# A change to a kernel

A Trainium2 kernel in raw Bass. Each change is traced through the code before it is run; then its result is given, and at the end why.

## The inputs

From the reference program:

~~~python
D_MODEL = 1024
BATCH = 1
SEQ = 512
DEPTH = 1
DEC_BATCH = 8
DEC_SEQ = 8
PAST_LEN = 2048
PAGE_SIZE = 128
HEAD_DIM = 64
SCALE = HEAD_DIM ** -0.5
BLOCK = 128
STEPS = 128
POOL_WINDOWS = (2, 4, 8, 16)
POOL_GROUPS = len(POOL_WINDOWS)
POOL_CH = 128
POOL_WIDTH = POOL_GROUPS * POOL_CH
POOL_OUT = D_MODEL // POOL_GROUPS
POOL_STATE = max(POOL_WINDOWS) - 1
DIL_GROUPS = ((STEPS * 1, 1), (STEPS * 4, 4), (STEPS * 16, 16))
N_DIL = len(DIL_GROUPS)
DIL_HEADS = 4
DIL_WIDTH = N_DIL * DIL_HEADS * HEAD_DIM
DIL_OUT = DIL_HEADS * HEAD_DIM
SWA_WINDOW = STEPS
SWA_HEADS = 8
SWA_KV_HEADS = 2
SWA_GROUP = SWA_HEADS // SWA_KV_HEADS
N_BUCKETS = 32
MAX_DISTANCE = 2048
N_ATTN_HEADS = N_DIL * DIL_HEADS + SWA_HEADS
N_EXPERTS = 64
TOP_K = 8
EXPERT_FF = 256
SHARED_FF = 256
ROUTED_SCALE = 2.5
MOE_BLOCK = 128
EPS = 1e-6
IN_WIDTH = sum(IN_SPLITS)
kernel_name = 'hybrid_pool_dilated_swa_moe_step'
~~~

The reference program's inputs, by name, type and shape:

~~~text
x_prompt: float32 [1, 512, 1024]
x_sample: float32 [8, 8, 1024]
cache_b1: float32 [1, 8, 128, 2, 4, 64]
cache_b2: float32 [1, 8, 512, 2, 4, 64]
cache_b3: float32 [1, 8, 2048, 2, 4, 64]
cache_c: float32 [1, 8, 128, 2, 2, 64]
state_pool: float32 [1, 8, 15, 512]
c_prompt: float32 [1, 1024]
c_sample: float32 [8, 1024]
rel_bias: float32 [32, 20]
w_ada: float32 [1, 1024, 6144]
b_ada: float32 [1, 6144]
g_pre_mix: float32 [1, 1024]
g_post_mix: float32 [1, 1024]
g_pre_ffn: float32 [1, 1024]
g_post_ffn: float32 [1, 1024]
w_in: float32 [1, 1024, 6656]
pool_w: float32 [1, 4, 128, 256]
pool_scale: float32 [1, 1024]
w_b_up: float32 [1, 256, 1024]
w_c_up: float32 [1, 512, 1024]
sinks: float32 [1, 8]
w_out: float32 [1, 1024, 1024]
w_router: float32 [1, 1024, 64]
router_bias: float32 [1, 64]
we_gate: float32 [1, 64, 1024, 256]
we_up: float32 [1, 64, 1024, 256]
we_down: float32 [1, 64, 256, 1024]
ws_gate: float32 [1, 1024, 256]
ws_up: float32 [1, 1024, 256]
ws_down: float32 [1, 256, 1024]
~~~

## The kernel

This version passes the check below. Parts that the changes do not touch are left out, as marked.

~~~python
from contextlib import ExitStack
import numpy as np
import concourse.bass as bass
from concourse import mybir
F32 = mybir.dt.float32
I32 = mybir.dt.int32
U32 = mybir.dt.uint32
ACT = mybir.ActivationFunctionType
ALU = mybir.AluOpType
AX = mybir.AxisListType.X
P = 128
D = 1024
KD = D // P
SEQ = 512
NB, NT = 8, 8
NS = NB * NT
TOK = SEQ + NS
PT_ = SEQ // P
TILES = PT_ + 1
HD = 64
SCALE = HD ** -0.5
POOLW = (2, 4, 8, 16)
PSTATE = 15
GATE0 = 3584
NE, TOPK, FF = 64, 8, 256
RSCALE = 2.5
EPS = 1e-6
MASK = -1e30
NBLK = (TOK * TOPK + NE * (P - 1)) // P // 2 * 2 + 2
CACHE = (128, 512, 2048)
BINS = 33
GW = 384
NK = 136
SK = P + NS
def parts(t):
    return P if t < PT_ else NS
def toks(t):
    return slice(t * P, t * P + parts(t))
def plan():
    fills = []
    ring = {"set": list(range(8)), "n": 0}
    def fill(key, who, bank=None):
        if bank is None:
            bank = ring["set"][ring["n"] % len(ring["set"])]
            ring["n"] += 1
        fills.append((key, who, bank))
    fill(("gtab", 0), "D")
    fill(("gtab", 1), "D")
    fill(("gtab", 2), "D")
    for n in range(7):
        fill(("stab", n), "A")
    fill(("cT",), "D")
    for g in range(4):
        fill(("ada", g), "D")
    for t in range(TILES):
        for h in range(2):
            fill(("hT", t, h), "AD"[h])
            if t < 4:
                fill(("ada", 4 + 2 * t + h), "D")
    fill(("state",), "D")
    for c in range(4):
        for h in range(2):
# ... lines 63 to 91 left out
        for key in after_unit(s - LAGO):
# ... lines 93 to 149 left out
UNITS = ([(k, t, p) for k in (1, 2) for t in range(4) for p in range(2)]
         + [(0, t, p) for t in range(4) for p in range(2)]
         + [("C", t, p) for t in range(4) for p in range(4)])
LAGT, LAGO = 2, 3
NKF = 54
COMBINE_AT = 27
def heads(unit):
    kind, _, p = unit
    return [2 * p, 2 * p + 1] if kind == "C" else [p, p + 2]
def key_blocks(unit):
    kind, t, _ = unit
    if kind in (1, 2):
        return [(t, 0)]
    return ([(t - 1, 0)] if t else []) + [(t, P)]
def head_cols(unit):
    return P if unit[0] in (1, 2) else 2 * P
def after_unit(u):
    if u < 0 or u >= len(UNITS):
        return []
    out = []
    kind, t, p = UNITS[u]
    if kind == "C" and p == 3:
        out.append(("ocT", t))
    if u == COMBINE_AT + 3:
        out += [("bT", t) for t in range(PT_)]
    return out
def key_fills():
    blocks = [("C", b, 0, 0) for b in range(NB)]
    blocks += [(0, b, 0, p) for b in range(NB) for p in range(2)]
    blocks += [(1, b, r, p) for b in range(NB) for r in range(4) for p in range(2)]
    blocks += [(2, b, r, p) for b in range(NB) for r in range(8) for p in range(2)]
    return [blocks[4 * n:4 * n + 4] for n in range(NKF)]
# ... lines 182 to 186 left out
        for key in [("c0", 0), ("c1", 0), ("c1", 1)] + [("c2", q) for q in range(4)]:
# ... lines 188 to 194 left out
SLOT = 4096
A_HT = 4 * SLOT
A_QT = A_HT + KD * TOK
A_KT = A_QT + 10 * TOK
A_KTM = A_KT + 7 * TOK
A_VTM = A_KTM + TILES * 896
A_ZT = A_VTM + TILES * 896
A_BT = A_ZT + 4 * TOK
A_OCT = A_BT + 2 * TOK
A_SC = A_OCT + 4 * TOK
ARENA = 52480
UE = 16 + SEQ + NB * (PSTATE + NT)
def consts():
    def bucket(d):
        n = np.asarray(d, np.int64)
        log = np.log(np.maximum(n, 1) / 16) / np.log(2048 / 16)
        return np.where(n < 16, n, np.minimum(16 + (log * 16).astype(np.int64), 31))
# ... lines 212 to 247 left out
def build(nc, x_prompt, x_sample, cache_b1, cache_b2, cache_b3, cache_c, state_pool, c_prompt, c_sample,
# ... lines 249 to 252 left out
    PLAN = plan()
    INDEX = {key: n for n, (key, _, _) in enumerate(PLAN)}
    RANK = {}
    for n, (key, who, _) in enumerate(PLAN):
        RANK[key] = sum(1 for k in PLAN[:n] if k[1] == who)
    LOADS = loads()
    KEYS = key_fills()
    caches = (cache_b1, cache_b2, cache_b3)
    outs_p, outs_s = (b1_p, b2_p, b3_p), (b1_s, b2_s, b3_s)
    with ExitStack() as ctx:
        def sem(name):
            return ctx.enter_context(nc.semaphore(name))
        def sb(name, shape, dt=F32):
            return ctx.enter_context(nc.sbuf_tensor(name, shape, dt))
        arena = sb("arena", [P, ARENA])
        def at(off, *dims):
            n = int(np.prod(dims))
            v = arena[:, off:off + n]
            if len(dims) == 2:
                v = v.rearrange("p (a b) -> p a b", b=dims[1])
            if len(dims) == 3:
                v = v.rearrange("p (a b c) -> p a b c", b=dims[1], c=dims[2])
            return v
# ... lines 276 to 295 left out
        psb = [ctx.enter_context(nc.psum_tensor(f"bank{n}", [P, 512], F32))[:, :] for n in range(8)]
# ... lines 297 to 300 left out
        toep = nc.dram_tensor("toep", [20, P, GW], F32, kind="Internal").ap()
        sbias = nc.dram_tensor("sbias", [20, NT, NK], F32, kind="Internal").ap()
        mods = nc.dram_tensor("mods", [9, 6, D], F32, kind="Internal").ap()
        fold = nc.dram_tensor("fold", [2, SEQ, 264], F32, kind="Internal").ap()
        h2rows = nc.dram_tensor("h2rows", [TOK, D], F32, kind="Internal").ap()
        yacc = nc.dram_tensor("yacc", [TOK + P, D], F32, kind="Internal").ap()
        slot = [at(n * SLOT, SLOT) for n in range(4)]
        hT = at(A_HT, KD, TOK)
# ... lines 309 to 316 left out
        xall = at(A_QT, TILES, D)
        hbuf = at(A_KT, 2, D)
        modb = at(A_KTM, 4, D)
        ada = at(A_VTM, 6 * D)
        gains = at(A_VTM + 6 * D, 4 * D)
        crow = at(A_VTM + 10 * D, 2 * D)
        junk = at(A_VTM + 12 * D, D)
        cT = at(A_VTM + 13 * D, KD, 9)
        relT = at(A_VTM + 13 * D + 80, 20)
        oh_top = at(0, 3 * GW)
        oh_smp = at(3 * GW, 3 * NT * NK)
        gtab = at(SLOT + 512, 3 * GW)
        stab = at(SLOT + 512 + 3 * GW, 3 * NT * NK)
        ping = at(A_SC, 2, UE)
        uS = at(A_SC + 2 * UE, 4, NS)
        staterow = at(A_SC + 2 * UE + 4 * NS, 512)
# ... lines 333 to 360 left out
        A_SG = 18432
# ... lines 362 to 365 left out
        A_M = A_H2 + 14848
# ... lines 367 to 370 left out
        A_R = A_M + 9 * D
# ... lines 372 to 404 left out
        fills_done = sem("fills_done")
# ... lines 406 to 408 left out
        consts_in, x_in, crow_in, gains_in, badd_in = (sem(n) for n in
                                                       ("consts_in", "x_in", "crow_in", "gains_in", "badd_in"))
        onehots_in = sem("onehots_in")
        c_exp, c_silu = sem("c_exp"), sem("c_silu")
        tables_out, mods_out, modb_in = sem("tables_out"), sem("mods_out"), sem("modb_in")
# ... lines 414 to 432 left out
        moe_in, rexp_ready, masks_ready, onehot_ready = (sem(n) for n in (
            "moe_in", "rexp_ready", "masks_ready", "onehot_ready"))
        sexpg, sact_ready = sem("shared_exp"), sem("shared_act")
        ohs_ready, tables_ready, bexp_ready = sem("ohs_ready"), sem("tables_ready"), sem("bexp_ready")
        copies_out = sem("copies_out")
# ... lines 438 to 449 left out
        def wait_fill(eng, key):
            eng.wait_ge(fills_done, INDEX[key] + 1)
            return psb[PLAN[INDEX[key]][2]]
        def wait_emptied(eng, key):
            eng.wait_ge(emptied[PLAN[INDEX[key]][1]], RANK[key] + 1)
        def bank_for(pe, key):
            n = INDEX[key]
            bank = PLAN[n][2]
            for m in range(n - 1, -1, -1):
                if PLAN[m][2] == bank:
                    wait_emptied(pe, PLAN[m][0])
                    break
            return psb[bank]
        def slot_of(key):
            return next(s for k, s in LOADS if k == key)
        def pieces(key):
            n = {"ada": 1, "in": 1, "wc": 1, "gate": 3, "wout": 1, "wsgu": 2, "wsd": 2}.get(key[0])
            if n is None:
                n = {"c0": 16, "c1": 4, "c2": 2}[key[1]]
            return n
        def slot_total(key):
            s = slot_of(key)
            total = 0
            for k, q in LOADS:
                if q == s:
                    total += 16 * pieces(k)
                if k == key:
                    return total
        def wait_load(eng, key):
            eng.wait_ge(slot_in[slot_of(key)], slot_total(key))
            return slot[slot_of(key)]
        LAST = {("ada", g): ("ada", g) for g in range(12)}
# ... lines 482 to 490 left out
        LAST.update({("wout", h): ("mix", TILES - 1, h) for h in range(2)})
        vals_used = sem("vals_used")
        VORD = [("c0", 0), ("c1", 0), ("c1", 1), ("c2", 0), ("c2", 1), ("c2", 2), ("c2", 3)]
        U_OUTS = 1 + NB
        COPIES = 5 * NB
        KV_OUTS = 2 * (4 * 2 + 2 + NB * 4)
        gather_ticks = sem("gather_ticks")
# ... lines 498 to 504 left out
        def _(sp):
            def load(key):
# ... lines 507 to 513 left out
                if before is not None:
                    if before[0] == "V" and before != ("V", "c2", 3):
                        sp.wait_ge(vals_used, VORD.index(before[1:]) + 1)
                    else:
                        sp.wait_ge(fills_done, INDEX[LAST[before]] + 1)
                elif s == 0:
                    sp.wait_ge(fills_done, INDEX[("stab", 6)] + 1)
                elif s == 1:
                    sp.wait_ge(tables_out, 16 * 8)
                elif s == 2:
                    sp.wait_ge(tables_out, 16 * 8)
                to, done = slot[s], slot_in[s]
                if key[0] == "ada":
                    g = key[1]
# ... lines 528 to 535 left out
                elif key[0] in "KV":
                    kv = "KV".index(key[0])
                    if key[1] == "c0":
                        for b in range(NB):
                            sp.dma_start(to[:, 128 * b:128 * b + 128],
                                         cache_c[0, b, :, kv, :, :].rearrange("i h d -> i (h d)")).then_inc(done, 16)
                            sp.dma_start(to[:, 1024 + 256 * b:1280 + 256 * b],
                                         cache_b1[0, b, :, kv, :, :].rearrange("i h d -> i (h d)")).then_inc(done, 16)
                    elif key[1] == "c1":
                        for b in range(4):
# ... lines 546 to 569 left out
                    sp.dma_start(to[:, 0:2048], ws_down[0].rearrange("(p k) n -> p (k n)", k=2)).then_inc(done, 16)
                    sp.dma_start(to[:, 2048:2560].rearrange("p (k n) -> p k n", k=KD),
                                 w_router[0].rearrange("(p k) n -> p k n", k=KD)).then_inc(done, 16)
            sp.dma_start(ident[:], const[:, 0:P]).then_inc(consts_in, 16)
            sp.dma_start(misc[:], const[:, 3 * P:4 * P]).then_inc(consts_in, 16)
            sp.dma_start(recip[:], const[:, 4 * P:4 * P + 64].rearrange("p (g n) -> p g n", g=4)
                         ).then_inc(consts_in, 16)
            sp.dma_start(crow[0:1, 0:D], c_prompt[:, :]).then_inc(crow_in, 16)
            sp.dma_start(crow[1:9, 0:D], c_sample[:, :]).then_inc(crow_in, 16)
            sp.dma_start(oh_top[0:BINS, :], onehot_top).then_inc(onehots_in, 16)
            sp.dma_start(oh_smp[0:BINS, :], onehot_smp).then_inc(onehots_in, 16)
            sp.dma_start(relT[0:32, :], rel_bias).then_inc(onehots_in, 16)
            sp.dma_start(xall[:, 0:PT_, :], x_prompt[0].rearrange("(t p) d -> p t d", p=P)).then_inc(x_in, 16)
            sp.dma_start(xall[0:NS, PT_, :], x_sample.rearrange("b t d -> (b t) d")).then_inc(x_in, 16)
            sp.dma_start(ada[0:9, :], b_ada.broadcast_to([9, 6 * D])).then_inc(badd_in, 16)
            for n, g in enumerate((g_pre_mix, g_post_mix, g_pre_ffn, g_post_ffn)):
                sp.dma_start(gains[0:9, n * D:(n + 1) * D], g.broadcast_to([9, D])).then_inc(gains_in, 16)
            sp.dma_start(sinkb[:], sinks.broadcast_to([P, 8])).then_inc(gains_in, 16)
            for b in range(2):
                sp.dma_start(sinkr[64 * b:64 * b + 64, :],
                             bass.AP(tensor=sinks.tensor, offset=sinks.offset, ap=[[1, 8], [0, 8], [1, 1]])
                             ).then_inc(gains_in, 16)
            sp.dma_start(pscale[:], pool_scale[0].rearrange("(m p) -> p m", p=P), allow_slow_non_contiguous=True).then_inc(gains_in, 16)
            wait_emptied(sp, ("gtab", 2))
            for n, h0, h1 in ((0, 0, 4), (1, 4, 8), (2, 8, 12), (0, 12, 20)):
                sp.dma_start(toep[h0:h1], gtab[h0:h1, n * GW:(n + 1) * GW].unsqueeze(1).broadcast_to(
                    [h1 - h0, P, GW])).then_inc(tables_out, 16)
            wait_emptied(sp, ("stab", 6))
            for n, h0, h1 in ((0, 0, 4), (1, 4, 8), (2, 8, 12), (0, 12, 20)):
                sp.dma_start(sbias[h0:h1].rearrange("h t k -> h (t k)"),
                             stab[h0:h1, n * NT * NK:(n + 1) * NT * NK]).then_inc(tables_out, 16)
            for g in range(4):
                load(("ada", g))
            sp.wait_ge(mods_rows, 1)
            sp.dma_start(mods[:, 0:2, :], ada[0:9, 0:2 * D].rearrange("p (a b) -> p a b", b=D)).then_inc(mods_out, 16)
            sp.wait_ge(mods_out, 16)
            def spread(to, rows, done):
                for n, q in enumerate(rows):
                    sp.dma_start(to[:, 2 * n, :], mods[0:1, q, :].broadcast_to([P, D])).then_inc(done, 16)
                    for b in range(NB):
                        sp.dma_start(to[NT * b:NT * b + NT, 2 * n + 1, :],
                                     mods[1 + b:2 + b, q, :].broadcast_to([NT, D])).then_inc(done, 16)
            spread(modb, (1, 0), modb_in)
            for g in range(4, 12):
                load(("ada", g))
            sp.dma_start(staterow[0:NB * PSTATE, :], state_pool[0].rearrange("b t c -> (b t) c")).then_inc(state_in, 16)
            for g in range(4):
                load(("in", g))
            sp.wait_ge(mods_rows, 2)
            sp.dma_start(mods[:, 2:6, :], ada[0:9, 2 * D:6 * D].rearrange("p (a b) -> p a b", b=D)).then_inc(mods_out, 16)
            for g in range(4, 7):
                load(("in", g))
            wait_emptied(sp, ("uout", 1))
            sp.dma_start(pool_p[0, 0], uouts[0:PSTATE, 0, :]).then_inc(u_out, 16)
            for b in range(NB):
                sp.dma_start(pool_s[0, b, PSTATE - NT:PSTATE, :], uouts[NT * b:NT * b + NT, 1, :]).then_inc(u_out, 16)
            sp.wait_ge(z_ready, 1)
            sp.wait_ge(u_out, 16 * U_OUTS)
            for n in range(8):
                for j in range(2 if n < 2 or n > 3 else 4):
                    if n < 2:
                        h, off, w, pos = n + 2 * j, 127, 256, 256 * j
# ... lines 632 to 638 left out
            for t in range(TILES):
# ... lines 640 to 643 left out
                for kv, src in ((0, kTM), (1, vTM)):
# ... lines 645 to 653 left out
                    if t == PT_:
                        for b in range(NB):
                            for g in range(3):
                                n = CACHE[g]
                                sp.dma_start(outs_s[g][0, b, n - NT:n, kv, :, :].rearrange("t h d -> t (h d)"),
                                             src[NT * b:NT * b + NT, t, 256 * g:256 * g + 256]).then_inc(kv_out, 16)
                            sp.dma_start(c_s[0, b, P - NT:P, kv, :, :].rearrange("t h d -> t (h d)"),
                                         src[NT * b:NT * b + NT, t, 768:896]).then_inc(kv_out, 16)
# ... lines 662 to 730 left out
            sp.wait_ge(d_done, 2 * n_pairs + 2)
            sp.dma_start(g2mod[:, 0, :], mods[0:1, 5, :].broadcast_to([P, D])).then_inc(g2_in, 16)
            for b in range(NB):
                sp.dma_start(g2mod[NT * b:NT * b + NT, 1, :],
                             mods[1 + b:2 + b, 5, :].broadcast_to([NT, D])).then_inc(g2_in, 16)
            for j in range(2):
                sp.wait_ge(y_out[j], 16 * n_pairs)
# ... lines 738 to 741 left out
            for t in range(TILES):
# ... lines 743 to 745 left out
                else:
                    sp.dma_start(y_s.rearrange("b t d -> (b t) d"), x1[0:NS, t, :]).then_inc(kv_out, 16)
            sp.wait_ge(kv_out, 16 * (KV_OUTS + TILES))
            sp.wait_ge(u_out, 16 * U_OUTS)
            sp.wait_ge(copies_out, 16 * COPIES)
        @block.gpsimd
        def _(pool):
            steps = [0]
            def link(ins):
                steps[0] += 1
                ins.then_inc(pool_step, 1)
                pool.wait_ge(pool_step, steps[0])
            for b in range(NB):
                for c, o, n in ((cache_b3, b3_s, CACHE[2]), (cache_b2, b2_s, CACHE[1]),
                                (cache_b1, b1_s, CACHE[0]), (cache_c, c_s, P)):
                    pool.dma_start(o[0, b, 0:n - NT].rearrange("i v h d -> i (v h d)"),
                                   c[0, b, NT:n].rearrange("i v h d -> i (v h d)")).then_inc(copies_out, 16)
                pool.dma_start(pool_s[0, b, 0:PSTATE - NT, :], state_pool[0, b, NT:PSTATE, :]).then_inc(copies_out, 16)
            for t in range(TILES):
                n = parts(t)
                s = t // PT_
# ... lines 767 to 804 left out
                    link(last)
                else:
                    last.then_inc(z_ready, 1)
            for t in range(TILES):
                n = parts(t)
                s = t // PT_
                pool.wait_ge(hA_ready, TILES + t + 1)
# ... lines 812 to 846 left out
        def _(act):
            steps = [0]
            def link(ins):
                steps[0] += 1
                ins.then_inc(act_step, 1)
                act.wait_ge(act_step, steps[0])
            def empty(key, out, pick=lambda b: b):
                bank = wait_fill(act, key)
                act.activation(out, pick(bank), ACT.Copy).then_inc(emptied["A"], 1)
            for n in range(7):
                w = min(480, 3 * NT * NK - 480 * n)
                empty(("stab", n), stab[0:20, 480 * n:480 * n + w], lambda b: b[0:20, 0:w])
            act.wait_ge(crow_in, 32)
            act.activation(crow[0:9, D:2 * D], crow[0:9, 0:D], ACT.Exp, scale=-1.0).then_inc(c_exp, 1)
            def norm_stats(n, src, junk_to):
                for t in range(TILES):
                    r = parts(t)
                    if t:
                        act.wait_ge(ssq_ready, TILES * n + t)
                    act.activation(junk_to[0:r, :], src[0:r, t, :], ACT.Square,
                                   accum_out=stat[0:r, n, t:t + 1]).then_inc(ssq_ready, 1)
                act.wait_ge(ms_ready, n + 1)
                act.activation(stat[:, n, :], stat[:, n, :], ACT.Sqrt).then_inc(root_ready, 1)
            act.wait_ge(x_in, 32)
            act.wait_ge(ubuf_ready, 1)
            norm_stats(0, xall, junk)
            def scaled_rows(first, n, src, hb, keys):
                act.wait_ge(rn_ready, n + 1)
                for t in range(TILES + 1):
                    if t < TILES:
                        r = parts(t)
                        if t >= 2:
                            wait_fill(act, (keys, t - 2, 1))
                            if first:
                                act.wait_ge(h2_out, 16 * (t - 1))
                        act.activation(hb[0:r, t % 2, :], src[0:r, t, :], ACT.Copy,
                                       scale=stat[0:r, n, t:t + 1]).then_inc(xn_ready, 1)
                    if t >= 1:
                        u = t - 1
                        r = parts(u)
                        empty((keys, u, 0), (h2T if first else hT)[:, 0:4, toks(u)],
                              lambda b: b[:, 0:4 * r].rearrange("p (k n) -> p k n", k=4))
# ... lines 889 to 915 left out
            act.wait_ge(z_ready, 1)
            empty(("uout", 0), uouts[0:PSTATE, 0, :], lambda b: b[0:PSTATE, :])
            empty(("uout", 1), uouts[0:NS, 1, :], lambda b: b[0:NS, :])
            for m in range(0, 7, 2):
                empty(("kT", m), kT[:, m, 0:SEQ])
            for s in range(len(UNITS) + LAGO):
                u = s - LAGT
# ... lines 923 to 1000 left out
            def shared_rest(t):
                r = parts(t)
                empty(("saT", t), saT[:, :, 0:r], lambda b: b[:, 0:2 * r].rearrange("p (k n) -> p k n", k=2))
                for h in range(2):
                    empty(("sy", t, h), ysh[0:r, t, 512 * h:512 * h + 512], lambda b: b[0:r, :])
# ... lines 1006 to 1041 left out
        def _(dve):
            steps = [0]
            def link(ins):
                steps[0] += 1
                ins.then_inc(dve_step, 1)
                dve.wait_ge(dve_step, steps[0])
            def empty(key, out, pick=lambda b: b):
                bank = wait_fill(dve, key)
                dve.tensor_copy(out, pick(bank)).then_inc(emptied["D"], 1)
            dve.memset(relT[32:33, :], MASK).then_inc(onehot_ready, 1)
            dve.memset(stat[:], 1.0).then_inc(ubuf_ready, 1)
            for n in range(3):
                empty(("gtab", n), gtab[0:20, n * GW:(n + 1) * GW], lambda b: b[0:20, 0:GW])
            dve.wait_ge(c_exp, 1)
            ce = crow[0:9, D:2 * D]
            link(dve.tensor_scalar(ce, ce, 1.0, None, ALU.add))
            link(dve.reciprocal(ce, ce))
            dve.tensor_tensor(crow[0:9, 0:D], crow[0:9, 0:D], ce, ALU.mult).then_inc(c_silu, 1)
            empty(("cT",), cT, lambda b: b[:, 0:P].rearrange("p (k n) -> p k n", k=KD)[:, :, 0:9])
            dve.wait_ge(gains_in, 16 * 8)
            link(dve.tensor_scalar(sinkb[:], sinkb[:], -1.0, None, ALU.mult))
            dve.wait_ge(badd_in, 16)
            def ada_group(g):
                bank = wait_fill(dve, ("ada", g))
                v = ada[0:9, 512 * g:512 * g + 512]
                dve.tensor_tensor(v, bank[0:9, :], v, ALU.add).then_inc(emptied["D"], 1)
            def ada_row(q, gain, plus, mark):
                v = ada[0:9, q * D:(q + 1) * D]
                wait_emptied(dve, ("ada", 2 * q + 1))
                ins = dve.scalar_tensor_tensor(v, v, plus, gains[0:9, gain * D:(gain + 1) * D], ALU.add, ALU.mult)
                if mark:
                    ins.then_inc(mods_rows, 1)
            for g in range(4):
                ada_group(g)
            ada_row(1, 0, 1.0, True)
            def norm_root(n, count):
                dve.wait_ge(ssq_ready, TILES * (n + 1))
                dve.tensor_scalar(stat[:, n, :], stat[:, n, :], 1.0 / D, EPS, ALU.mult, ALU.add).then_inc(ms_ready, 1)
                dve.wait_ge(root_ready, n + 1)
                dve.reciprocal(stat[:, n, :], stat[:, n, :]).then_inc(rn_ready, 1)
            norm_root(0, 0)
            for t in range(TILES):
                r, s = parts(t), t // PT_
                if t == 0:
# ... lines 1086 to 1090 left out
                    u = t - 1
                    w = parts(u)
                    empty(("hT", u, 1), hT[:, 4:8, toks(u)], lambda b: b[:, 0:4 * w].rearrange("p (k n) -> p k n", k=4))
                if t >= 1:
                    ada_group(4 + 2 * (t - 1))
                    ada_group(5 + 2 * (t - 1))
            empty(("hT", PT_, 1), hT[:, 4:8, SEQ:TOK], lambda b: b[:, 0:4 * NS].rearrange("p (k n) -> p k n", k=4))
            ada_row(2, 1, 0.0, False)
            ada_row(4, 2, 1.0, False)
# ... lines 1100 to 1108 left out
            for c in range(4):
# ... lines 1110 to 1112 left out
                dve.tensor_copy(uS[:, c, :], new)
                dve.tensor_copy(us[:, c, :, PSTATE:], new.rearrange("p (b t) -> p b t", b=NB)).then_inc(emptied["D"], 1)
            for c in range(6):
                empty(("q", c, 1), qT[:, c, 288:TOK], lambda b: b[:, 0:288])
# ... lines 1117 to 1131 left out
                bank = wait_fill(dve, ("kvc", t))
                dve.tensor_copy(kTM[:, t, 768:896], bank[:, 0:128])
                dve.tensor_copy(vTM[:, t, 768:896], bank[:, 128:256]).then_inc(emptied["D"], 1)
            for m in (1, 3, 5):
                empty(("kT", m), kT[:, m, 0:SEQ])
            empty(("kTs",), kT[:, :, SEQ:TOK], lambda b: b[:, 0:7 * NS].rearrange("p (m n) -> p m n", m=7))
            def outputs(u):
# ... lines 1139 to 1194 left out
                    def view(x):
                        return x.rearrange("p (h c) -> p h c", h=2)[:, :, lo:]
# ... lines 1197 to 1296 left out
                    dve.tensor_tensor(msum[:, 1, :], bank[:, 0:288], gs[:, 1, :], ALU.mult).then_inc(emptied["D"], 1)
                    bank = wait_fill(dve, ("oc", m, h))
                    dve.tensor_tensor(msum[:, 2, :], bank[:, 0:288], gs[:, 2, :], ALU.mult).then_inc(emptied["D"], 1)
# ... lines 1300 to 1303 left out
            for h in range(2):
                for t in (1, 3):
                    empty(("mix", t, h), mixed[:, t, 512 * h:512 * h + 512])
            norm_root(1, 0)
            dve.wait_ge(rn_ready, 2)
            dve.wait_ge(gmod_in, 16 * 9)
            dve.wait_ge(xres_in, 32)
            for t in range(TILES):
                r, s = parts(t), t // PT_
                link(dve.scalar_tensor_tensor(mixed[0:r, t, :], mixed[0:r, t, :], stat[0:r, 1, t:t + 1],
                                              gmod[0:r, s, :], ALU.mult, ALU.mult))
                dve.tensor_tensor(x1[0:r, t, :], x1[0:r, t, :], mixed[0:r, t, :], ALU.add).then_inc(x1_ready, 1)
            norm_root(2, 0)
            dve.wait_ge(modf_in, 16 * 18)
            for t in range(TILES + 1):
                if t < TILES:
# ... lines 1320 to 1345 left out
            def shared_act(t):
                r = parts(t)
                wait_emptied(dve, ("sgu", t))
                e, g, u = (sgat[0:r, n, :] for n in range(3))
                link(dve.tensor_scalar(e, e, 1.0, None, ALU.add))
                link(dve.reciprocal(e, e))
                link(dve.tensor_tensor(g, g, e, ALU.mult))
                if t >= 1:
                    wait_fill(dve, ("saT", t - 1))
                dve.tensor_tensor(sact[0:r, :], g, u, ALU.mult).then_inc(sact_ready, 1)
# ... lines 1356 to 1369 left out
                dve.tensor_tensor(sel[0:r, t, :], bank[0:r, 0:NE], r0[0:r, :], ALU.add).then_inc(emptied["D"], 1)
# ... lines 1371 to 1414 left out
            dve.tensor_copy(addrow, addf).then_inc(emptied["D"], 1)
# ... lines 1416 to 1453 left out
        def _(pe):
            def close(ins):
                ins.then_inc(fills_done, 1)
            def mm(out, lhsT, rhs, first, last):
                return pe.matmul(out, lhsT, rhs, start=first, stop=last)
            pe.wait_ge(onehots_in, 48)
            pe.wait_ge(onehot_ready, 1)
            for n in range(3):
                bank = bank_for(pe, ("gtab", n))
                close(mm(bank[0:20, 0:GW], relT[0:BINS, :], oh_top[0:BINS, n * GW:(n + 1) * GW], True, True))
            for n in range(7):
                w = min(480, 3 * NT * NK - 480 * n)
                bank = bank_for(pe, ("stab", n))
                close(mm(bank[0:20, 0:w], relT[0:BINS, :], oh_smp[0:BINS, 480 * n:480 * n + w], True, True))
            pe.wait_ge(consts_in, 48)
            pe.wait_ge(c_silu, 1)
            bank = bank_for(pe, ("cT",))
            for k in range(KD):
                ins = pe.transpose(bank[:, 16 * k:16 * k + 9], crow[0:9, k:D:KD], ident[0:9, 0:9])
            close(ins)
            def ada_group(g):
                bank = bank_for(pe, ("ada", g))
                w = wait_load(pe, ("ada", g))
                if g == 0:
                    wait_emptied(pe, ("cT",))
                for k in range(KD):
                    ins = mm(bank[0:9, :], cT[:, k, :], w[:, 512 * k:512 * k + 512], k == 0, k == KD - 1)
                close(ins)
            def transposed_rows(key, t, src):
                r = parts(t)
                for h in range(2):
                    bank = bank_for(pe, (key, t, h))
                    for k in range(4):
                        ins = pe.transpose(bank[:, k * r:(k + 1) * r], src[0:r, 4 * h + k:D:KD], ident[0:r, 0:r])
                    close(ins)
                    if key == "hT" and t < 4:
                        ada_group(4 + 2 * t + h)
            for g in range(4):
                ada_group(g)
            for t in range(TILES):
                pe.wait_ge(h_ready, t + 1)
                transposed_rows("hT", t, hbuf[:, t % 2, :])
            pe.wait_ge(state_in, 16)
            bank = bank_for(pe, ("state",))
            n = NB * PSTATE
            for g in range(4):
                ins = pe.transpose(bank[:, g * P:g * P + n], staterow[0:n, g * P:(g + 1) * P], ident[0:n, 0:n])
            close(ins)
            def by_channel(key, w, col):
                for h in range(2):
                    bank = bank_for(pe, key + (h,))
                    for k in range(KD):
                        ins = mm(bank[:, 0:288], w[:, 512 * k + col:512 * k + col + P],
                                 hT[:, k, 288 * h:288 * h + 288], k == 0, k == KD - 1)
                    close(ins)
            def by_token(key, w, col, t, folded):
                bank = bank_for(pe, key)
                r = parts(t)
                for k in range(KD):
                    x = hT[:, k, t:SEQ:4] if folded and t < PT_ else hT[:, k, toks(t)]
                    ins = mm(bank[0:r, 0:256], x, w[:, 512 * k + col:512 * k + col + 256], k == 0, k == KD - 1)
                close(ins)
            for t in range(TILES):
                for h in range(2):
                    wait_emptied(pe, ("hT", t, h))
            w = wait_load(pe, ("in", 0))
            for c in range(4):
# ... lines 1521 to 1636 left out
            def cached(kv, kind, b, r, p):
                if kind == "C":
                    return slot[slot_of((kv, "c0", 0))][:, 128 * b:128 * b + 128]
                if kind == 0:
                    c = 1024 + 256 * b + 128 * p
                    return slot[slot_of((kv, "c0", 0))][:, c:c + 128]
                if kind == 1:
                    c = 1024 * (b % 4) + 256 * r + 128 * p
                    return slot[slot_of((kv, "c1", b // 4))][:, c:c + 128]
                c = 2048 * (b % 2) + 256 * r + 128 * p
                return slot[slot_of((kv, "c2", b // 2))][:, c:c + 128]
            def load_of(kv, kind, b):
                return (kv, "c0", 0) if kind in ("C", 0) else (kv, "c1", b // 4) if kind == 1 else (kv, "c2", b // 2)
            def row_cols(x, kind, b, r):
                if kind == "C":
                    return x[:, 64 * b:64 * b + 64]
                v = x.rearrange("p (b h t) -> p b h t", b=NB, h=2)[:, b]
                if kind == 0:
                    return x[:, 16 * b:16 * b + 16]
                if kind == 1:
                    return v[:, :, r::4]
                return v[:, :, r]
# ... lines 1659 to 1882 left out
_INS = ['x_prompt', 'x_sample', 'cache_b1', 'cache_b2', 'cache_b3', 'cache_c', 'state_pool', 'c_prompt',
# ... lines 1884 to 1886 left out
_OUTS = ([(1, SEQ, D), (NB, NT, D)]
         + [(1, 1, min(n, SEQ), 2, 4, HD) for n in CACHE] + [(1, 1, P, 2, 2, HD), (1, 1, PSTATE, 512)]
         + [(1, NB, n, 2, 4, HD) for n in CACHE] + [(1, NB, P, 2, 2, HD), (1, NB, PSTATE, 512)])
def kernel(**inputs):
# ... lines 1891 to 1896 left out
    for name, a in named:
        arrays["in_" + name] = a
        args.append(nc.dram_tensor("in_" + name, a.shape, mybir.dt.from_np(a.dtype), kind="ExternalInput").ap())
    for i, shape in enumerate(_OUTS):
        args.append(nc.dram_tensor(f"out_{i}", shape, F32, kind="ExternalOutput").ap())
# ... lines 1902 to 1905 left out
~~~

## The check

Each version is built for the chip and then run in the instruction-level simulator with its race detector on. The run must end, and the outputs must be finite and agree with the reference within bounds. A version can fail by a data race, a semaphore race, a deadlock, NaN or inf, wrong values, a read of memory that it has not written, or a refusal by the build. The simulator fills memory that was never written with NaN and refuses most reads of bytes that still belong to an earlier tile. The race detector takes semaphore waits and drains, with what follows from them, as order. Queue order serves between TensorE's matmuls and transposes, except in the row-tile case below; on another engine it does not order a compute instruction's write after an earlier compute instruction's read, whatever the distance. It also counts as data races, when nothing orders them, two engines on one PSUM bank and 32-partition quadrant, reads included; two matmuls from different row tiles of one tiling mode into one bank and quadrant; and two Pool instructions in which different Q7 cores both read or both write the same 16 partitions, the cores being counted from each operand's start partition. A wait on an engine's compute instruction covers its earlier compute instructions. Most reads of SBUF or PSUM bytes last written under another tensor's name are refused, padding included.

## Change 1, to the kernel above

~~~diff
--- before.py
+++ after.py
@@ -44,19 +44,20 @@
             bank = ring["set"][ring["n"] % len(ring["set"])]
             ring["n"] += 1
         fills.append((key, who, bank))
-    fill(("gtab", 0), "D")
-    fill(("gtab", 1), "D")
-    fill(("gtab", 2), "D")
+    fill(("cT",), "D")
+    for g in range(4):
+        fill(("ada", g), "D")
+    for n in range(3):
+        fill(("gtab", n), "D")
     for n in range(7):
         fill(("stab", n), "A")
-    fill(("cT",), "D")
-    for g in range(4):
+    for g in range(4, 8):
         fill(("ada", g), "D")
     for t in range(TILES):
         for h in range(2):
             fill(("hT", t, h), "AD"[h])
-            if t < 4:
-                fill(("ada", 4 + 2 * t + h), "D")
+        if t < 4:
+            fill(("ada", 8 + t), "D")
     fill(("state",), "D")
     for c in range(4):
         for h in range(2):
@@ -323,10 +324,10 @@
         junk = at(A_VTM + 12 * D, D)
         cT = at(A_VTM + 13 * D, KD, 9)
         relT = at(A_VTM + 13 * D + 80, 20)
-        oh_top = at(0, 3 * GW)
-        oh_smp = at(3 * GW, 3 * NT * NK)
-        gtab = at(SLOT + 512, 3 * GW)
-        stab = at(SLOT + 512 + 3 * GW, 3 * NT * NK)
+        oh_top = at(A_HT, 3 * GW)
+        oh_smp = at(A_HT + 3 * GW, 3 * NT * NK)
+        gtab = at(A_KT + 2 * D, 3 * GW)
+        stab = at(ARENA - 3 * NT * NK, 3 * NT * NK)
         ping = at(A_SC, 2, UE)
         uS = at(A_SC + 2 * UE, 4, NS)
         staterow = at(A_SC + 2 * UE + 4 * NS, 512)
@@ -491,6 +492,7 @@
         LAST.update({("wout", h): ("mix", TILES - 1, h) for h in range(2)})
         vals_used = sem("vals_used")
         VORD = [("c0", 0), ("c1", 0), ("c1", 1), ("c2", 0), ("c2", 1), ("c2", 2), ("c2", 3)]
+        COPY_AT = [("k", 0, 0), ("k", 2, 0), ("v", 0, 0), ("v", 2, 0), ("S", 4), ("S", 16), ("ga", 1, 0), ("ga", 4, 0)]
         U_OUTS = 1 + NB
         COPIES = 5 * NB
         KV_OUTS = 2 * (4 * 2 + 2 + NB * 4)
@@ -516,12 +518,6 @@
                         sp.wait_ge(vals_used, VORD.index(before[1:]) + 1)
                     else:
                         sp.wait_ge(fills_done, INDEX[LAST[before]] + 1)
-                elif s == 0:
-                    sp.wait_ge(fills_done, INDEX[("stab", 6)] + 1)
-                elif s == 1:
-                    sp.wait_ge(tables_out, 16 * 8)
-                elif s == 2:
-                    sp.wait_ge(tables_out, 16 * 8)
                 to, done = slot[s], slot_in[s]
                 if key[0] == "ada":
                     g = key[1]
@@ -570,12 +566,16 @@
                     sp.dma_start(to[:, 0:2048], ws_down[0].rearrange("(p k) n -> p (k n)", k=2)).then_inc(done, 16)
                     sp.dma_start(to[:, 2048:2560].rearrange("p (k n) -> p k n", k=KD),
                                  w_router[0].rearrange("(p k) n -> p k n", k=KD)).then_inc(done, 16)
+            sp.dma_start(crow[0:1, 0:D], c_prompt[:, :]).then_inc(crow_in, 16)
+            sp.dma_start(crow[1:9, 0:D], c_sample[:, :]).then_inc(crow_in, 16)
             sp.dma_start(ident[:], const[:, 0:P]).then_inc(consts_in, 16)
+            load(("ada", 0))
             sp.dma_start(misc[:], const[:, 3 * P:4 * P]).then_inc(consts_in, 16)
             sp.dma_start(recip[:], const[:, 4 * P:4 * P + 64].rearrange("p (g n) -> p g n", g=4)
                          ).then_inc(consts_in, 16)
-            sp.dma_start(crow[0:1, 0:D], c_prompt[:, :]).then_inc(crow_in, 16)
-            sp.dma_start(crow[1:9, 0:D], c_sample[:, :]).then_inc(crow_in, 16)
+            load(("ada", 1))
+            load(("ada", 2))
+            load(("ada", 3))
             sp.dma_start(oh_top[0:BINS, :], onehot_top).then_inc(onehots_in, 16)
             sp.dma_start(oh_smp[0:BINS, :], onehot_smp).then_inc(onehots_in, 16)
             sp.dma_start(relT[0:32, :], rel_bias).then_inc(onehots_in, 16)
@@ -590,15 +590,7 @@
                              bass.AP(tensor=sinks.tensor, offset=sinks.offset, ap=[[1, 8], [0, 8], [1, 1]])
                              ).then_inc(gains_in, 16)
             sp.dma_start(pscale[:], pool_scale[0].rearrange("(m p) -> p m", p=P), allow_slow_non_contiguous=True).then_inc(gains_in, 16)
-            wait_emptied(sp, ("gtab", 2))
-            for n, h0, h1 in ((0, 0, 4), (1, 4, 8), (2, 8, 12), (0, 12, 20)):
-                sp.dma_start(toep[h0:h1], gtab[h0:h1, n * GW:(n + 1) * GW].unsqueeze(1).broadcast_to(
-                    [h1 - h0, P, GW])).then_inc(tables_out, 16)
-            wait_emptied(sp, ("stab", 6))
-            for n, h0, h1 in ((0, 0, 4), (1, 4, 8), (2, 8, 12), (0, 12, 20)):
-                sp.dma_start(sbias[h0:h1].rearrange("h t k -> h (t k)"),
-                             stab[h0:h1, n * NT * NK:(n + 1) * NT * NK]).then_inc(tables_out, 16)
-            for g in range(4):
+            for g in range(4, 7):
                 load(("ada", g))
             sp.wait_ge(mods_rows, 1)
             sp.dma_start(mods[:, 0:2, :], ada[0:9, 0:2 * D].rearrange("p (a b) -> p a b", b=D)).then_inc(mods_out, 16)
@@ -610,11 +602,19 @@
                         sp.dma_start(to[NT * b:NT * b + NT, 2 * n + 1, :],
                                      mods[1 + b:2 + b, q, :].broadcast_to([NT, D])).then_inc(done, 16)
             spread(modb, (1, 0), modb_in)
-            for g in range(4, 12):
+            for g in range(7, 12):
                 load(("ada", g))
             sp.dma_start(staterow[0:NB * PSTATE, :], state_pool[0].rearrange("b t c -> (b t) c")).then_inc(state_in, 16)
             for g in range(4):
                 load(("in", g))
+            wait_emptied(sp, ("gtab", 2))
+            for n, h0, h1 in ((0, 0, 4), (1, 4, 8), (2, 8, 12), (0, 12, 20)):
+                sp.dma_start(toep[h0:h1], gtab[h0:h1, n * GW:(n + 1) * GW].unsqueeze(1).broadcast_to(
+                    [h1 - h0, P, GW])).then_inc(tables_out, 16)
+            wait_emptied(sp, ("stab", 6))
+            for n, h0, h1 in ((0, 0, 4), (1, 4, 8), (2, 8, 12), (0, 12, 20)):
+                sp.dma_start(sbias[h0:h1].rearrange("h t k -> h (t k)"),
+                             stab[h0:h1, n * NT * NK:(n + 1) * NT * NK]).then_inc(tables_out, 16)
             sp.wait_ge(mods_rows, 2)
             sp.dma_start(mods[:, 2:6, :], ada[0:9, 2 * D:6 * D].rearrange("p (a b) -> p a b", b=D)).then_inc(mods_out, 16)
             for g in range(4, 7):
@@ -625,6 +625,7 @@
                 sp.dma_start(pool_s[0, b, PSTATE - NT:PSTATE, :], uouts[NT * b:NT * b + NT, 1, :]).then_inc(u_out, 16)
             sp.wait_ge(z_ready, 1)
             sp.wait_ge(u_out, 16 * U_OUTS)
+            sp.wait_ge(tables_out, 16 * 8)
             for n in range(8):
                 for j in range(2 if n < 2 or n > 3 else 4):
                     if n < 2:
@@ -755,12 +756,6 @@
                 steps[0] += 1
                 ins.then_inc(pool_step, 1)
                 pool.wait_ge(pool_step, steps[0])
-            for b in range(NB):
-                for c, o, n in ((cache_b3, b3_s, CACHE[2]), (cache_b2, b2_s, CACHE[1]),
-                                (cache_b1, b1_s, CACHE[0]), (cache_c, c_s, P)):
-                    pool.dma_start(o[0, b, 0:n - NT].rearrange("i v h d -> i (v h d)"),
-                                   c[0, b, NT:n].rearrange("i v h d -> i (v h d)")).then_inc(copies_out, 16)
-                pool.dma_start(pool_s[0, b, 0:PSTATE - NT, :], state_pool[0, b, NT:PSTATE, :]).then_inc(copies_out, 16)
             for t in range(TILES):
                 n = parts(t)
                 s = t // PT_
@@ -805,6 +800,13 @@
                     link(last)
                 else:
                     last.then_inc(z_ready, 1)
+            for b in range(NB):
+                wait_fill(pool, COPY_AT[b])
+                for c, o, n in ((cache_b3, b3_s, CACHE[2]), (cache_b2, b2_s, CACHE[1]),
+                                (cache_b1, b1_s, CACHE[0]), (cache_c, c_s, P)):
+                    pool.dma_start(o[0, b, 0:n - NT].rearrange("i v h d -> i (v h d)"),
+                                   c[0, b, NT:n].rearrange("i v h d -> i (v h d)")).then_inc(copies_out, 16)
+                pool.dma_start(pool_s[0, b, 0:PSTATE - NT, :], state_pool[0, b, NT:PSTATE, :]).then_inc(copies_out, 16)
             for t in range(TILES):
                 n = parts(t)
                 s = t // PT_
@@ -853,9 +855,6 @@
             def empty(key, out, pick=lambda b: b):
                 bank = wait_fill(act, key)
                 act.activation(out, pick(bank), ACT.Copy).then_inc(emptied["A"], 1)
-            for n in range(7):
-                w = min(480, 3 * NT * NK - 480 * n)
-                empty(("stab", n), stab[0:20, 480 * n:480 * n + w], lambda b: b[0:20, 0:w])
             act.wait_ge(crow_in, 32)
             act.activation(crow[0:9, D:2 * D], crow[0:9, 0:D], ACT.Exp, scale=-1.0).then_inc(c_exp, 1)
             def norm_stats(n, src, junk_to):
@@ -870,6 +869,9 @@
             act.wait_ge(x_in, 32)
             act.wait_ge(ubuf_ready, 1)
             norm_stats(0, xall, junk)
+            for n in range(7):
+                w = min(480, 3 * NT * NK - 480 * n)
+                empty(("stab", n), stab[0:20, 480 * n:480 * n + w], lambda b: b[0:20, 0:w])
             def scaled_rows(first, n, src, hb, keys):
                 act.wait_ge(rn_ready, n + 1)
                 for t in range(TILES + 1):
@@ -916,6 +918,7 @@
             act.wait_ge(z_ready, 1)
             empty(("uout", 0), uouts[0:PSTATE, 0, :], lambda b: b[0:PSTATE, :])
             empty(("uout", 1), uouts[0:NS, 1, :], lambda b: b[0:NS, :])
+            act.wait_ge(tables_out, 16 * 8)
             for m in range(0, 7, 2):
                 empty(("kT", m), kT[:, m, 0:SEQ])
             for s in range(len(UNITS) + LAGO):
@@ -1050,8 +1053,6 @@
                 dve.tensor_copy(out, pick(bank)).then_inc(emptied["D"], 1)
             dve.memset(relT[32:33, :], MASK).then_inc(onehot_ready, 1)
             dve.memset(stat[:], 1.0).then_inc(ubuf_ready, 1)
-            for n in range(3):
-                empty(("gtab", n), gtab[0:20, n * GW:(n + 1) * GW], lambda b: b[0:20, 0:GW])
             dve.wait_ge(c_exp, 1)
             ce = crow[0:9, D:2 * D]
             link(dve.tensor_scalar(ce, ce, 1.0, None, ALU.add))
@@ -1074,6 +1075,10 @@
             for g in range(4):
                 ada_group(g)
             ada_row(1, 0, 1.0, True)
+            for n in range(3):
+                empty(("gtab", n), gtab[0:20, n * GW:(n + 1) * GW], lambda b: b[0:20, 0:GW])
+            for g in range(4, 8):
+                ada_group(g)
             def norm_root(n, count):
                 dve.wait_ge(ssq_ready, TILES * (n + 1))
                 dve.tensor_scalar(stat[:, n, :], stat[:, n, :], 1.0 / D, EPS, ALU.mult, ALU.add).then_inc(ms_ready, 1)
@@ -1091,9 +1096,7 @@
                     u = t - 1
                     w = parts(u)
                     empty(("hT", u, 1), hT[:, 4:8, toks(u)], lambda b: b[:, 0:4 * w].rearrange("p (k n) -> p k n", k=4))
-                if t >= 1:
-                    ada_group(4 + 2 * (t - 1))
-                    ada_group(5 + 2 * (t - 1))
+                    ada_group(8 + u)
             empty(("hT", PT_, 1), hT[:, 4:8, SEQ:TOK], lambda b: b[:, 0:4 * NS].rearrange("p (k n) -> p k n", k=4))
             ada_row(2, 1, 0.0, False)
             ada_row(4, 2, 1.0, False)
@@ -1132,6 +1135,7 @@
                 bank = wait_fill(dve, ("kvc", t))
                 dve.tensor_copy(kTM[:, t, 768:896], bank[:, 0:128])
                 dve.tensor_copy(vTM[:, t, 768:896], bank[:, 128:256]).then_inc(emptied["D"], 1)
+            dve.wait_ge(tables_out, 16 * 8)
             for m in (1, 3, 5):
                 empty(("kT", m), kT[:, m, 0:SEQ])
             empty(("kTs",), kT[:, :, SEQ:TOK], lambda b: b[:, 0:7 * NS].rearrange("p (m n) -> p m n", m=7))
@@ -1456,15 +1460,6 @@
                 ins.then_inc(fills_done, 1)
             def mm(out, lhsT, rhs, first, last):
                 return pe.matmul(out, lhsT, rhs, start=first, stop=last)
-            pe.wait_ge(onehots_in, 48)
-            pe.wait_ge(onehot_ready, 1)
-            for n in range(3):
-                bank = bank_for(pe, ("gtab", n))
-                close(mm(bank[0:20, 0:GW], relT[0:BINS, :], oh_top[0:BINS, n * GW:(n + 1) * GW], True, True))
-            for n in range(7):
-                w = min(480, 3 * NT * NK - 480 * n)
-                bank = bank_for(pe, ("stab", n))
-                close(mm(bank[0:20, 0:w], relT[0:BINS, :], oh_smp[0:BINS, 480 * n:480 * n + w], True, True))
             pe.wait_ge(consts_in, 48)
             pe.wait_ge(c_silu, 1)
             bank = bank_for(pe, ("cT",))
@@ -1486,13 +1481,24 @@
                     for k in range(4):
                         ins = pe.transpose(bank[:, k * r:(k + 1) * r], src[0:r, 4 * h + k:D:KD], ident[0:r, 0:r])
                     close(ins)
-                    if key == "hT" and t < 4:
-                        ada_group(4 + 2 * t + h)
             for g in range(4):
                 ada_group(g)
+            pe.wait_ge(onehots_in, 48)
+            pe.wait_ge(onehot_ready, 1)
+            for n in range(3):
+                bank = bank_for(pe, ("gtab", n))
+                close(mm(bank[0:20, 0:GW], relT[0:BINS, :], oh_top[0:BINS, n * GW:(n + 1) * GW], True, True))
+            for n in range(7):
+                w = min(480, 3 * NT * NK - 480 * n)
+                bank = bank_for(pe, ("stab", n))
+                close(mm(bank[0:20, 0:w], relT[0:BINS, :], oh_smp[0:BINS, 480 * n:480 * n + w], True, True))
+            for g in range(4, 8):
+                ada_group(g)
             for t in range(TILES):
                 pe.wait_ge(h_ready, t + 1)
                 transposed_rows("hT", t, hbuf[:, t % 2, :])
+                if t < 4:
+                    ada_group(8 + t)
             pe.wait_ge(state_in, 16)
             bank = bank_for(pe, ("state",))
             n = NB * PSTATE
~~~

### Trace

1. Hunks in order.
 - `plan`: `cT`, ada 0-3, gtab 0-2, stab 0-6, ada 4-7, then hT pairs, each of t < 4 followed by `("ada", 8 + t)`. This changes banks, INDEX and RANK.
 - Buffers: `oh_top` and `oh_smp` move to A_HT, `gtab` to A_KT + 2048, `stab` to the arena's end.
 - `COPY_AT`: eight fill keys.
 - SP `load`: the slot 0, 1 and 2 waits are removed.
 - SP: crow, ident and ada 0-3 load early; ada 4-6 before `mods_rows`, ada 7-11 after `spread`. The table writes move after in 0-3. A `tables_out` wait is added after the `u_out` wait, before the `for n in range(8)` loop.
 - Pool: the cache copies move after `z_ready`, each batch behind `wait_fill`.
 - ACT: the stab empties move after `norm_stats(0, xall, junk)`; a `tables_out` wait comes before kT.
 - DVE: the gtab empties and ada 4-7 come after `ada_row(1, ...)`; `ada_group(8 + u)` is in the loop; a `tables_out` wait comes before kT.
 - PE: the gtab and stab matmuls follow ada 0-3, then ada 4-7, then hT with `ada_group(8 + t)`.

2. Addresses in fp32 words: A_HT = 16384, A_QT = 20992, A_KT = 26752, A_KTM = 30784, A_VTM = 35264, A_SC = 45504. `oh_top` is 16384-17536 and `oh_smp` 17536-20800, inside the hT area. `gtab` is 28800-29952, between `hbuf` (ends 28800) and `modb` (starts 30784). `stab` is 49216-52480. Relevant early buffers end lower: junk at 48576, cT at 48648, relT at 48676. No early overlap appears among these. Buffers on lines 333 to 360 are left out, so later overlap with `stab` cannot be settled.

3. Are the removed slot waits still needed? They protected the one-hots in slot 0 and 1 and the tables in slots 1 and 2. None of these buffers lies below 16384 now, so the first slot loads meet nothing of theirs. `loads` is left out; four ada loads with distinct slots are consistent with the old waits.

4. Could hT be written while the one-hots are being read? The first hT write needs fill `("hT", 0, 0)` or `("hT", 0, 1)`, counted by `fills_done` after all stab matmuls. PE completes matmuls in program order, so `wait_fill` closes that.

5. Do PE, ACT and DVE follow the new plan order? PE: cT, ada 0-3, gtab, stab, ada 4-7, hT(t,0), hT(t,1), ada 8+t, matching. D ranks: cT, ada 0-3, gtab, ada 4-7, hT(0,1), ada 8, ..., hT(3,1), ada 11, hT(4,1); DVE's loop gives the same. A ranks: stab 0-6 then hT(t,0); ACT gives the same. The counters are consistent.

6. Bank numbers with `ring["n"] % 8`:
 - n=0 cT bank 0; n=1-4 ada 0-3 banks 1-4; n=5-7 gtab 0-2 banks 5-7.
 - n=8-14 stab 0-6 banks 0-6.
 - n=15 ada 4 bank 7; n=16 ada 5 bank 0; n=17 ada 6 bank 1; n=18 ada 7 bank 2.

 The omitted plan lines come later in the list and cannot alter these entries.

7. Does PE reach the end of stab? `bank_for` waits for the previous owner. For stab 0 it is cT; stab 1-4, ada 0-3; stab 5 and 6, gtab 0 and 1. All are emptied by DVE before it needs any stab. `c_exp` comes from ACT's first work, which precedes `norm_stats`. So stab 0-6 get filled. Ada 4 takes bank 7 after gtab 2, again DVE. It needs the load of ada 4, which waits at most on an early ada fill. Ada 4 completes, `fills_done` = 16.

8. Ada 5 takes bank 0, last owned by stab 0, whose `who` is "A". PE therefore waits `emptied["A"] >= 1` in `bank_for(pe, ("ada", 5))`. Who raises it, and when? ACT's first `empty(("stab", 0), ...)` now stands after `norm_stats(0, xall, junk)`.

9. Can ACT leave `norm_stats(0, ...)`? It issues five Square activations, raising `ssq_ready` to 5, then executes `act.wait_ge(ms_ready, n + 1)`, that is `ms_ready >= 1`, before the Sqrt. `ms_ready` is raised by DVE in `norm_root`: `dve.tensor_scalar(stat[:, n, :], ...).then_inc(ms_ready, 1)`. No other printed line raises it.

10. Where is DVE? Its order is ada 0-3, `ada_row(1, 0, 1.0, True)`, the three gtab empties, then `for g in range(4, 8): ada_group(g)`, and only then `norm_root(0, 0)`. `ada_group(4)` passes at `fills_done >= 16`. `ada_group(5)` waits `fills_done >= 17`, which is PE's ada 5.

11. The cycle is therefore: PE ada 5 waits for ACT to empty stab 0; ACT waits for `ms_ready` from DVE; DVE waits for the fill of ada 5 from PE. Is there an escape through a spare bank or an early ACT increment? Every one of the eight banks is already in use and ada 5's is fixed at 0. `emptied["A"]` has no increment before the stab empties, since ACT's Exp raises `c_exp` and the Squares raise `ssq_ready`. Nothing escapes. In the old order ACT emptied stab before `norm_stats`, and DVE reached `norm_root(0, 0)` after ada 3 only.

12. Does anything fail before that point? crow, ident and ada 0 are covered by `crow_in`, `consts_in` and `wait_load`. `consts_in` 48 and `onehots_in` 48 still count three DMAs each. The relT memset writes row 32 while the DMA writes rows 0-31, disjoint. The `mods` write follows `mods_rows`, incremented by the last DVE op on that range, and `ada_row` waits for its group's emptied count. The moved mods rows 0 and 1 use ada 0:2048 only, while DVE's ada 4 writes 2048 onward. These hold.

13. Remaining places: SP cannot finish the ada loads either, as ada 9's turn depends on later fills; the table writes stand behind them and never matter. Pool's copies behind `COPY_AT` are never reached. Their keys and any overlap with `stab` stay unsettled but would be met only later.

14. Forecast: the three-engine cycle of steps 8-11 exists on every schedule and is met before any of the unsettled later accesses, so the kernel should hang, with PE at ada 5, DVE at the same fill and ACT at `ms_ready`.

Verdict before the run: it deadlocks (chance of passing: 2 in 100).

### Result

The version deadlocked.

~~~text
DeadlockException: Deadlock detected!
simulate(): machine quiescent with 22 timeline(s) still parked — deadlock:
  core 0 I-107: parked on SemWait { wait: SyncWait { sync_type: semaphore, id: 100, ant_name: Some("fills_done"), wait_mode: sem_ge_imm, wait_value: Some(17), wait_reg: None }, receive_overhead_ns: 0 }
  core 0 I-1791: parked on SemWait { wait: SyncWait { sync_type: semaphore, id: 100, ant_name: Some("fills_done"), wait_mode: sem_ge_imm, wait_value: Some(17), wait_reg: None }, receive_overhead_ns: 7 }
  core 0 I-3443: parked on SemWait { wait: SyncWait { sync_type: semaphore, id: 101, ant_name: Some("emptied_by_act"), wait_mode: sem_ge_imm, wait_value: Some(1), wait_reg: None }, receive_overhead_ns: 12 }
  core 0 I-653: parked on SemWait { wait: SyncWait { sync_type: semaphore, id: 126, ant_name: Some("hA_ready"), wait_mode: sem_ge_imm, wait_value: Some(1), wait_reg: None }, receive_overhead_ns: 8 }
  core 0 I-929: parked on SemWait { wait: SyncWait { sync_type: semaphore, id: 128, ant_name: Some("ms_ready"), wait_mode: sem_ge_imm, wait_value: Some(1), wait_reg: None }, receive_overhead_ns: 8 }
[cut]
~~~

## Trying a fix

Steps 8 to 11 found it: the waits for `fills_done` 17, `emptied_by_act` 1 and `ms_ready` 1 are their cycle; the message is cut. DVE must raise `ms_ready` before awaiting ada 5, so its ada 4-7 belong after `norm_root(0, 0)`; ACT keeps its new order.

~~~diff
--- before.py
+++ after.py
@@ -1078,6 +1078,4 @@
             for n in range(3):
                 empty(("gtab", n), gtab[0:20, n * GW:(n + 1) * GW], lambda b: b[0:20, 0:GW])
-            for g in range(4, 8):
-                ada_group(g)
             def norm_root(n, count):
                 dve.wait_ge(ssq_ready, TILES * (n + 1))
@@ -1086,4 +1084,6 @@
                 dve.reciprocal(stat[:, n, :], stat[:, n, :]).then_inc(rn_ready, 1)
             norm_root(0, 0)
+            for g in range(4, 8):
+                ada_group(g)
             for t in range(TILES):
                 r, s = parts(t), t // PT_
~~~

DVE now waits only for the five Squares and the Sqrt before ada 4; neither needs ada 5. ACT then empties `stab`, which frees bank 0. `norm_root` adds nothing to `emptied["D"]`, so the ranks stand. The risk is a fault that the hang hid: a buffer from the left-out lines may overlap `stab` before the `tables_out` waits. That makes a pass likely but not sure. Chance of passing: 66 in 100.

The patched version passed the check.

The run confirms that the cycle is gone and that no second fault lay behind it in the simulator; the patched version was not run on a chip. The patch cures the fault and keeps the rest of the change. The forecast's "waits only for the five Squares and the Sqrt before ada 4" is false: the gtab fills are awaited first. DVE gives up ada 4's place ahead of the norm, though that fill needs no `ms_ready`.

## Why change 1 failed

The deciding rule comes from the code: each `wait_ge` in the cycle needs an increment that the cycle withholds on every schedule. The same semaphore waits would hang a chip; not run there.

The trace in hindsight. The forecast was right. Step 8, joined with steps 9 and 10, decided it. Step 11 is false in "Every one of the eight banks is already in use": `ada_group(4)` has emptied bank 7 before DVE reaches its wait for ada 5, so seven, banks 0-6, still hold stab fills. Ada 5 is fixed at bank 0, so the cycle stands. Step 3's slots and step 13's claim about ada 9 rest on the left-out `loads`. The failing run stopped before the overlap of `stab` with left-out buffers and the waits on the `COPY_AT` fills could matter; the patched version ran through them and passed, so neither holds a fault that the check finds.

To carry over. When fills in a fixed bank ring or their empties move within an engine's order, take each fill that reuses a bank and follow its previous owner's emptying engine through every wait before that empty, checking that none needs that fill or a later one, directly or through another engine.
